# A change to a kernel

A Trainium2 kernel in Tile. Each change is traced through the code before it is run; then its result is given, and at the end why.

## The inputs

From the reference program:

~~~python
D_MODEL = 2048
BATCH = 1
SEQ = 256
DEPTH = 1
GRID_W = 64
WIN_H = 8
WIN_W = 16
Q_BLOCK = 128
HEAD_DIM = 128
NA_WIDTH = D_MODEL // 2
NA_HEADS = NA_WIDTH // HEAD_DIM
SSM_WIDTH = D_MODEL // 4
SSM_CH = 16
SSM_GROUPS = SSM_WIDTH // SSM_CH
SSM_STATE = 64
MEM_WIDTH = D_MODEL // 4
MEM_HEADS = 4
MEM_HEAD_DIM = MEM_WIDTH // MEM_HEADS
N_MEM = 256
MIX_WIDTH = NA_WIDTH + SSM_WIDTH + MEM_WIDTH
IN_WIDTH = 3 * NA_WIDTH + SSM_WIDTH + MEM_WIDTH
D_FF = 4 * D_MODEL
EPS = 1e-6
DT_MIN = 1e-3
DT_MAX = 1e-1
LAM_RE_MAX = -1e-4
kernel_name = "hybrid_natten_s5_memory_block"
_first_inputs = setup_inputs
_narrow_inputs = setup_inputs
~~~

The reference program's inputs, by name, type and shape:

~~~text
x: float32 [1, 256, 2048]
mem: float32 [1, 256, 2048]
norm_mix_pre: float32 [1, 2048]
w_in: float32 [1, 2048, 4096]
na_rpb: float32 [1, 8, 15, 31]
ssm_lam_re: float32 [1, 2, 32, 64]
ssm_lam_im: float32 [1, 2, 32, 64]
ssm_log_dt: float32 [1, 2, 32]
ssm_b_re: float32 [1, 2, 32, 64, 16]
ssm_b_im: float32 [1, 2, 32, 64, 16]
ssm_c_re: float32 [1, 2, 32, 16, 64]
ssm_c_im: float32 [1, 2, 32, 16, 64]
ssm_d: float32 [1, 32, 16]
w_glu: float32 [1, 512, 512]
b_glu: float32 [1, 512]
mem_norm: float32 [1, 2048]
w_mem_kv: float32 [1, 2048, 1024]
out_norm_na: float32 [1, 1024]
out_norm_ssm: float32 [1, 512]
out_norm_mem: float32 [1, 512]
w_out: float32 [1, 2048, 2048]
norm_mix_post: float32 [1, 2048]
norm_mlp_pre: float32 [1, 2048]
w_ff1: float32 [1, 2048, 8192]
w_ff2: float32 [1, 8192, 2048]
norm_mlp_post: float32 [1, 2048]
~~~

## The kernel

This version passes the check below. Parts that the changes do not touch are left out, as marked.

~~~python
import math
from contextlib import ExitStack
import numpy as np
import concourse.bass as bass
import concourse.tile as tile
from concourse import mybir
from concourse._compat import with_exitstack
from concourse.masks import make_identity
F32 = mybir.dt.float32
F32R = mybir.dt.float32r
I32 = mybir.dt.int32
AF = mybir.ActivationFunctionType
ALU = mybir.AluOpType
AX = mybir.AxisListType
PSUM = bass.MemoryType.PSUM
S = 256
D = 2048
KT = D // 128
DFF = 4 * D
GRID_W = 64
WIN_H = 8
WIN_W = 16
NAH = 8
MEMH = 4
EPS = 1e-6
LAM_RE_MAX = -1e-4
WSTEP, WROW = 576, 1248
NB = S // 4
LEV = 6
SCALE = 128 ** -0.5
MASKED = -3.0e38
WIN_K = 160
CH = 8
G1 = 6
HALF = DFF // 2 // 128
LASTK = 12
MARGIN = 200.0
LAG = (1200.0, 2600.0, 1600.0)
SH_V = 1e9
SH_G = 500.0
BACK_V, BACK_G, BACK_A, BACK_TREE = 2600.0, 4000.0, 3000.0, 1700.0
WARM0, WARM1 = 7, 10
SUM_LAG = 5000.0
LAM_BACK = 900.0
GLU_AT = 2
V_PRE, V_MEM, V_NA, V_SSM, V_MO, V_POST, V_MLP, V_BGLU, V_D, NV = 0, 16, 32, 40, 44, 48, 64, 80, 84, 88
def plan():
    p = []
    def k_outer(m, cols, rows=KT):
        for k in range(rows):
            p.extend((m, k, c) for c in cols)
    def out_outer(m, cols, ks):
        for c in cols:
            p.extend((m, k, c) for k in ks)
    k_outer("w_in", list(range(24, 28)) + list(range(28, 32)))
    k_outer("w_mem_kv", range(8), KT - 2)
    for cols in (range(4), range(4, 8)):
        for k in range(KT - 2, KT):
            p.extend(("w_mem_kv", k, c) for c in cols)
    for g in range(2):
        k_outer("w_in", range(16 + 4 * g, 20 + 4 * g))
        for h in range(4 * g, 4 * g + 4):
            out_outer("w_in", (h, 8 + h), range(KT))
    for ks in (range(12, 16), range(8), range(8, 12)):
        for o in range(4):
            if o == GLU_AT and len(ks) == 8:
                out_outer("w_glu", range(4), range(4))
            for k in ks:
                p.extend(("w_out", k, c) for c in range(4 * o, 4 * o + 4))
    for h in range(2):
        b = HALF * h
        if h == 0:
            k_outer("w_ff1", range(b, b + G1))
            out_outer("w_ff1", range(b + G1, b + HALF), range(KT))
        else:
            out_outer("w_ff1", range(b, b + HALF), range(KT))
        for o in range(4):
            for k in range(b, b + HALF):
                p.extend(("w_ff2", k, c) for c in range(4 * o, 4 * o + 4))
    assert len(p) % CH == 0
    return p
def stream(mats):
    p = plan()
    out = np.empty((len(p) // CH, 128, CH, 128), np.float32)
    flat = {n: w.reshape(w.shape[0] // 128, 128, w.shape[1] // 128, 128) for n, w in mats.items()}
    for i, (m, k, c) in enumerate(p):
        out[i // CH, :, i % CH, :] = flat[m][k, :, c, :]
    return out.reshape(len(p) // CH, 128, CH * 128)
@with_exitstack
def hybrid_kernel(ctx: ExitStack, tc: tile.TileContext, A: dict, out: bass.AP, dbg=None):
    nc = tc.nc
    ctx.enter_context(tc.manual_schedule())
    mult, add, sub = ALU.mult, ALU.add, ALU.subtract
    clk = dict(V=0.0, G=0.0, A=0.0, E=0.0)
    chain = [None, 0.0]
    def book(e, cost):
        t = max(clk[e], clk["E"])
        if chain[0] is not None and chain[0] != e:
            t = max(t, chain[1])
        clk[e] = t + cost
        if chain[0] is not None:
            chain[:] = [e, t + cost + MARGIN]
    class Engine:
        def __init__(self, e, raw):
            self.e, self.raw = e, raw
        def __getattr__(self, name):
            f = getattr(self.raw, name)
            e = self.e
            def call(o, *a, **kw):
                n = 1
                for d in o.shape[1:]:
                    n *= d
                if e == "E":
                    m = a[0].shape[-1]
                    if name == "transpose":
                        c = 110.0 if n == 128 else 50.0
                    elif a[0].dtype == F32R:
                        c = n * 0.4225
                    else:
                        c = max(n, 128) * 1.69 * (0.31 if m == 32 else 1.0 if m > 64 else 0.27) if n > 4 else 110.0
                elif name == "tensor_reduce":
                    c = 80 + 1.04 * a[0].shape[1] * a[0].shape[2]
                elif e == "A":
                    c = (205 + 0.83 * n + (80 if isinstance(kw.get("scale"), bass.AP) or "bias" in kw else 0)
                         + (186 if "accum_out" in kw else 0))
                elif e == "V":
                    c = (72 if n > 64 else 140) + n * {"tensor_copy": 0.52, "reciprocal": 8.0, "tensor_tensor_scan": 1.04,
                                   "tensor_scalar": 0.76, "memset": 0.3}.get(name, 1.04)
                else:
                    c = 155 + n * {"tensor_scalar": 0.9, "memset": 0.0, "tensor_copy": 1.6}.get(name, 2.1)
                if e == "V" and n > 64 and name == "tensor_tensor" and any(
                        abs(x.ap[-1][0]) >= 4 for x in (o, a[0]) if x.ap[-1][1] > 1):
                    c += 0.9 * n
                book(e, c)
                return f(o, *a, **kw)
            return call
    V, G, ACT, PE = (Engine(e, r) for e, r in zip("VGAE", (nc.vector, nc.gpsimd, nc.scalar, nc.tensor)))
    const = ctx.enter_context(tc.tile_pool(name="const", bufs=1))
    wpool = ctx.enter_context(tc.tile_pool(name="wpool", bufs=3))
    small = ctx.enter_context(tc.tile_pool(name="small", bufs=4))
    ps = ctx.enter_context(tc.tile_pool(name="ps", bufs=1, space=PSUM))
    def acc():
        return ps.tile([128, 512], F32, name="acc", tag="bank", bufs=6)
    def att():
        return ps.tile([128, 512], F32, name="att", tag="bank", bufs=6)
    def big():
        return ps.tile([128, 1024], F32, name="big", tag="big", bufs=1)
    def tt(eng, o, a, b, op):
        eng.tensor_tensor(o, a, b, op=op)
    def stt(o, a, s, b, op0, op1):
        V.scalar_tensor_tensor(o, a, s, b, op0=op0, op1=op1)
    def ts(o, a, s1, op0, s2=None, op1=None, eng=None):
        if op1 is None:
            (eng or V).tensor_scalar(o, a, s1, None, op0=op0)
        else:
            (eng or V).tensor_scalar(o, a, s1, s2, op0=op0, op1=op1)
    def act(o, i, f=AF.Copy, **kw):
        ACT.activation(o, i, f, **kw)
    def split_task(h, l, src, g):
        act(h, src, AF.Copy, scale=g)
        yield
        stt(l, src, g, h.bitcast(F32), mult, sub)
    def split(h, l, src, g):
        act(h, src, AF.Copy, scale=g)
        stt(l, src, g, h.bitcast(F32), mult, sub)
    BD2 = const.tile([128, 2, 6, 128], F32, name="BD2")
    V.memset(BD2.rearrange("p a b c -> p (a b c)"), 0.0)
    BD = BD2[:, 0]
    vecs = const.tile([128, NV], F32, name="vecs")
    nc.scalar.dma_start(vecs, A["vecs"])
    dummy = small.tile([128, 2], F32, name="dummy", bufs=1)
    act(dummy, BD[:, 0, 0:2], AF.Exp)
    lam = const.tile([128, 3, 32], F32, name="lam")
    nc.scalar.dma_start(lam, A["lam"])
    def keep_warm(p, n):
        for _ in range(n):
            PE.matmul(p[:, 0:128], BD[:, 0, :], BD[:, 1, :], start=True, stop=True, skip_group_check=True)
    keep_warm(acc(), WARM0)
    ident = const.tile([128, 128], F32, name="ident")
    make_identity(nc, ident)
    ones = const.tile([128, 2], F32, name="ones")
    G.memset(ones, 1.0)
    mhalf = const.tile([128, 2], F32, name="mhalf")
    G.memset(mhalf, -0.5)
    pmask = const.tile([128, 2], F32, name="pmask")
    V.tensor_reduce(pmask, ident.rearrange("p (a j c) -> p j a c", a=4, j=2), axis=AX.XY, op=add)
    def col(base, i=0):
        return vecs[:, base + i:base + i + 1]
    tasks = []
    BACK = dict(V=BACK_V, G=BACK_G, A=BACK_A, v=BACK_TREE)
    def spawn(gen, pri=1, uses="VA", after=None):
        i = sum(1 for t in tasks if t[0] <= pri)
        tasks.insert(i, [pri, gen, clk[after] + MARGIN + LAG[min(pri, 2)] if after else clk["E"], uses])
        return gen
    def live(gen):
        return any(t[1] is gen for t in tasks)
    def step(t):
        chain[:] = ["", clk["E"]]
        try:
            more = next(t[1])
            t[2] = (clk["E"] if more is True or not chain[0] else
                    chain[1] + (LAG[min(t[0], 2)] if more else LAG[0] if t[0] <= 1 else 0.0))
        except StopIteration:
            tasks[:] = [u for u in tasks if u is not t]
            more = False
        chain[0] = None
        return more is True
    no_tree = [False]
    def tick():
        for t in list(tasks):
            more = t[2] <= clk["E"] and not (no_tree[0] and t[3] == "v")
            while more and all(clk[e.upper()] - clk["E"] < BACK[e] for e in t[3]):
                more = step(t)
    def drain(g, enough=lambda: False):
        while live(g) and not enough():
            me = next(t for t in tasks if t[1] is g)
            was = dict(clk)
            clk["E"] = max(clk["E"], me[2])
            step(me)
            if clk == was:
                for t in list(tasks):
                    if t is not me:
                        step(t)
                if clk == was:
                    clk["E"] += 500.0
    def after(ns):
        t = clk["E"] + ns
        while clk["E"] < t:
            yield
    def wait_for(g):
        while live(g):
            yield
    def done(e):
        t = clk[e] + MARGIN
        while clk["E"] < t:
            yield
    wsrc = A["w"]
    NCHUNK = wsrc.shape[0]
    AHEAD, PREF = 2, 3
# ... lines 240 to 250 left out
    def cuts(c):
        return [0, 256, 512, CH * 128] if c == 0 else [0, CH * 128]
    def w_dma(upto):
        while W.nd <= min(upto, NCHUNK - 1):
            c = W.nd
            for f in before_dma.pop(c, ()):
                f()
            W.raw[c] = wpool.tile([128, CH * 128], F32, name="wraw", tag="wraw", bufs=3)
            for a, b in zip(cuts(c), cuts(c)[1:]):
                nc.sync.dma_start(W.raw[c][:, a:b], wsrc[c][:, a:b])
            W.nd += 1
    def conv_high(c):
        w_dma(c)
        for f in before_conv.pop(c, ()):
            f()
        keep = LASTK // 2 if c >= NCHUNK - LASTK // 2 else 0
        W.con[c] = tuple((hold[0] if keep else wpool).tile([128, CH * 128], F32R, name=n, tag=n, bufs=keep or 3)
                         for n in ("wh", "wl"))
        if c:
            act(W.con[c][0], W.raw[c])
    def conv_low(c):
        h, l = W.con[c]
        r = W.raw.pop(c)
        for a, b in zip(cuts(c), cuts(c)[1:]):
            if c == 0:
                act(h[:, a:b], r[:, a:b])
            tt(V, l[:, a:b], r[:, a:b], h[:, a:b].bitcast(F32), sub)
        W.end[c] = max(clk["A"], clk["V"])
        w_dma(c + PREF)
    def w_conv(upto):
        while W.nv <= min(upto, NCHUNK - 1):
            conv_high(W.nv)
            conv_low(W.nv)
            W.nv += 1
# ... lines 285 to 300 left out
    def mm3(o, wh, wl, xh, xl, start, stop):
        PE.matmul(o, wh, xh, start=start, stop=False, skip_group_check=True)
        PE.matmul(o, wh, xl, start=False, stop=False, skip_group_check=True)
        PE.matmul(o, wl, xh, start=False, stop=stop, skip_group_check=True)
    def mm_tok(o, fh, fl, wh, wl, start, stop):
        PE.matmul(o, fh, wh, start=start, stop=False, skip_group_check=True)
        PE.matmul(o, fh, wl, start=False, stop=False, skip_group_check=True)
        PE.matmul(o, fl, wh, start=False, stop=stop, skip_group_check=True)
    def rms(srcs, inv, name, bank=att, bcast=True, root=None, copy=True):
        v = small.tile([128, 2], F32, name="rv", tag="rv")
# ... lines 311 to 320 left out
        r = const.tile([128, 2], F32, name="rs_" + name)
        (root or rsqrt)(r, v)
        if not copy:
            keep_warm(p, WARM1)
# ... lines 325 to 334 left out
        b = const.tile([128, 256], F32, name="rb_" + name, tag="rb", bufs=3)
# ... lines 336 to 338 left out
    def run(g):
        while True:
            try:
                next(g)
            except StopIteration as e:
                return e.value
    def rsqrt(r, v):
        h = small.tile([128, 2], I32, name="rh", tag="rh")
        y = small.tile([128, 2], F32, name="ry", tag="ry")
        t = small.tile([128, 2], F32, name="rt", tag="rt")
        ts(h, v.bitcast(I32), 1, ALU.logical_shift_right)
        ts(y.bitcast(I32), h, -1.0, mult, 1597463007.0, add)
        ts(v, v, 0.5, mult)
        for i in range(3):
            tt(V, t, y, y, mult)
            stt(t, t, 1.0 if i < 2 else -1.0, v, mult, mult)
            stt(r if i == 2 else y, t, -1.5 if i < 2 else 1.5, y, add, mult)
    def rsqrt_pool(r, v):
        n = v.shape[1]
        y = small.tile([128, 2], F32, name="ry", tag="ry")[:, 0:n]
        t = small.tile([128, 2], F32, name="rt", tag="rt")[:, 0:n]
        tt(G, y, v, mhalf[:, 0:n], ALU.pow)
        tt(V, t, y, y, mult)
        stt(t, t, -0.5, v, mult, mult)
        stt(r, t, 1.5, y, add, mult)
    A1 = ExitStack()
    A2 = ExitStack()
    a1 = A1.enter_context(tc.tile_pool(name="a1", bufs=1, side="left"))
    a2 = A2.enter_context(tc.tile_pool(name="a2", bufs=1, side="right"))
    xH = a1.tile([128, KT, 256], F32R, name="xH", tag="x16", bufs=2)
    xL = a1.tile([128, KT, 256], F32R, name="xL", tag="x16", bufs=2)
    xst, mst = {}, {}
    sums = {}
    def x_in(k0, k1):
        q = k0 // 8
        if q not in xst:
            xst[q] = a2.tile([128, 8, 256], F32, name="xst", tag="AB", bufs=2)
        nc.sync.dma_start(xst[q][:, k0 - 8 * q:k1 - 8 * q, :], A["xT"][:, k0:k1, :])
    def m_in(q):
        mst[q] = a1.tile([128, 4, 256], F32, name="mst", tag="xst", bufs=2)
        nc.sync.dma_start(mst[q], A["memT"][:, 4 * q:4 * q + 4, :])
    def sumsq(name, src, eng=None, **kw):
        if name not in sums:
            sums[name] = a1.tile([128, 256], F32, name="sum_" + name, tag="sums", bufs=2)
            act(sums[name], src, AF.Square, **kw)
            return
        q = a1.tile([128, 256], F32, name="sq", tag="sq", bufs=2)
        act(q, src, AF.Square, **kw)
        tt(G, sums[name], sums[name], q, add)
    def x_prep(k):
        src = xst[k // 8][:, k % 8, :]
        split(xH[:, k, :], xL[:, k, :], src, col(V_PRE, k))
    tokst, part = {}, {}
    TOK = D // 2
    def tok_in(name, i):
        tokst[name, i] = a1.tile([128, TOK], F32, name="tokst", tag="v", bufs=2)
        t, h = i // 2, i % 2
        nc.sync.dma_start(tokst[name, i], A[name][:, t, h * TOK:(h + 1) * TOK])
    def tok_sum(name, i):
        if name not in part:
            part[name] = small.tile([128, 2, 2], F32, name="part_" + name, bufs=1)
        t, h = i // 2, i % 2
        q = tokst.pop((name, i))
        act(q, q, AF.Square, accum_out=part[name][:, t, h:h + 1])
    memS = {}
    def m_prep(k):
        src = mst[k // 4][:, k % 4, :]
        m = a1.tile([128, 2, 256], F32R, name="memS", tag="asb", bufs=4)
        memS[k] = m
        split(m[:, 0, :], m[:, 1, :], src, col(V_MEM, k))
    def at(table, c, f, *a):
        table.setdefault(c, []).append(lambda: f(*a))
    for k in range(KT):
        c = k if k < 2 else 1 + k // 2
# ... lines 413 to 425 left out
    def t32(name):
        return const.tile([128, 32], F32, name=name)
    lr, th, lbr, lbi, cfr, cfi = (t32(n) for n in ("lr", "th", "lbr", "lbi", "cfr", "cfi"))
    pw = a2.tile([128, LEV, 3, 32], F32, name="pw")
    def s32(name):
        return small.tile([128, 32], F32, name=name, tag=name, bufs=1)
    def gs(eng, o, a, s1, op0, s2=None, op1=None):
        if s2 is None and eng is G:
            s2, op1 = 0.0, add
        lam_ops[eng.e].append(lambda: ts(o, a, s1, op0, s2, op1, eng=eng))
    def gt(eng, o, a, b, op):
        lam_ops[eng.e].append(lambda: tt(eng, o, a, b, op))
    def gst(eng, o, a, c, b, op0, op1):
        if eng is V:
            lam_ops["V"].append(lambda: stt(o, a, c, b, op0, op1))
        else:
            u = s32("u")
            gs(G, u, a, c, op0)
            gt(G, o, u, b, op1)
    def horner(eng, p, x, cs):
        gs(eng, p, x, cs[0], mult)
        for c in cs[1:]:
            gst(eng, p, p, c, x, add, mult)
    def nearest(eng, k, x, f):
        gs(eng, k, x, f, mult, 12582912.0, add)
        gs(eng, k, k, -12582912.0, add)
    def minus(eng, r, x, k, parts):
        for i, c in enumerate(parts):
            gst(eng, r, k, -c, x if i == 0 else r, mult, add)
    def exp32(o, x):
        t, n, r = s32("et"), s32("ek"), s32("er")
        ni = small.tile([128, 32], I32, name="eni", tag="eni", bufs=1)
        gs(V, o, x, 88.0, ALU.min, -87.0, ALU.max)
        nearest(V, n, o, 1.4426950408889634)
        minus(V, r, o, n, (0.693359375, -2.12194440054690583e-4))
        gs(V, ni, n, 127.0, add, 8388608.0, mult)
        horner(V, t, r, [1.0 / math.factorial(i) for i in range(7, 0, -1)])
        gst(V, o, t, 1.0, ni.bitcast(F32), add, mult)
    lam_ops = dict(V=[], G=[])
    def lam_list():
        LR, LI, LD = lam[:, 0, :], lam[:, 1, :], lam[:, 2, :]
# ... lines 467 to 470 left out
        gt(V, th, LI, dt, mult)
        lam_ops["V"].append(lambda: spawn(lam_task("G"), 2, "G"))
        gs(V, lr, LR, LAM_RE_MAX, ALU.min)
        gt(V, mag, lr, dt, mult)
# ... lines 475 to 477 left out
        gt(V, den, den, dt, add)
        lam_ops["V"].append(lambda: V.reciprocal(den, den))
        lam_ops["V"].append(lambda: den_done.append(1))
        nearest(G, k, th, 2 / math.pi)
        minus(G, r, th, k, (1.5703125, 4.837512969970703125e-4, math.pi / 2 - 1.5703125 - 4.837512969970703125e-4))
# ... lines 483 to 512 left out
        gt(G, cfi, a, den, mult)
        lam_ops["G"].append(lambda: lam_done.append(1))
        pc, psn = lbr, lbi
        for l in range(-1, LEV):
# ... lines 517 to 524 left out
            pc, psn = a, b
        lam_ops["G"].append(lambda: pw_done.append(1))
    def lam_task(e):
        if e == "V":
            lam_list()
        else:
            yield from until(lambda: den_done)
        for f in lam_ops[e]:
            f()
            while clk[e] > clk["E"] + LAM_BACK:
                yield
    W0, CC, XS = {}, {}, {}
    def bcd(x, u0, n, k):
        return x[:, 8 * u0:8 * (u0 + n)][:, None, :, None].to_broadcast([128, 2, 8 * n, k])
    uT = a2.tile([128, 4, 256], F32, name="uT")
    U4 = a2.tile([128, 16, NB], F32, name="U4")
    loaded = {}
    def load_b(ut):
        W0[ut] = a2.tile([128, 2, 2, 4, 2, 16], F32, name="W0", tag="W0", bufs=2)
        raw = W0[ut].rearrange("p d c q j b -> p (d c q j b)")[:, 0:256]
        nc.sync.dma_start(raw, A["b"][:, ut])
        loaded[ut] = raw, clk["E"] + 6000.0
    def prep_b(ut):
        yield from until(lambda: ut in loaded and clk["E"] > loaded[ut][1])
        raw = loaded[ut][0]
        wf = a2.tile([128, WROW], F32, name="W", tag="W", bufs=1)
        def power(l):
            a, n = (3 - l) * 16, WSTEP + (2 * l - 3) * 16
            return (wf[:, a:a + 2 * n].rearrange("p (d x) -> p d x", d=2)[:, :, 0:512]
                    .rearrange("p d (n l b) -> p d n l b", n=8, l=4)[:, :, :, 0, :])
        par = a2.tile([128, 4, 2, 2, 4], F32, name="par", tag="par", bufs=1)
        for i, x in enumerate((cfr, cfi, lbr, lbi)):
            act(par[:, i], x[:, 8 * ut:8 * ut + 8].rearrange("p (d q) -> p d q", d=2)[:, :, None, :]
                .to_broadcast([128, 2, 2, 4]))
        yield from done("A")
        for l in range(4):
            o = power(l)
            src = power(l - 1) if l else raw.rearrange("p (d n b) -> p d n b", d=2, n=8)
            r_, i_ = (par[:, 2 * min(l, 1) + i].rearrange("p d c q -> p d (c q)")[:, :, :, None]
                      .to_broadcast([128, 2, 8, 16]) for i in range(2))
            t = a2.tile([128, 2, 8, 16], F32, name="pt", tag="pt", bufs=1)
            tt(V, t, src, i_, mult)
            tt(V, o, src, r_, mult)
            tt(V, o[:, :, 0:4], o[:, :, 0:4], t[:, :, 4:8], sub)
            tt(V, o[:, :, 4:8], o[:, :, 4:8], t[:, :, 0:4], add)
            yield True
        yield from done("V")
        for d in range(2):
            act(W0[ut][:, d].rearrange("p c q j b -> p (c q) j b"),
                power(0)[:, d][:, :, None, :].to_broadcast([128, 8, 2, 16]))
        w0_done.add(ut)
        if ut % 2 == 0:
            XS[ut // 2] = a2.tile([128, 2, 16, NB], F32, name="XS", tag="AB", bufs=2)
        yield from done("A")
        for d in range(2):
            wt = a2.tile([128, 2, 4, 64], F32, name="W1T", tag="W1T", bufs=2)
            p = att()
            for n in range(8):
                for j in range(2):
                    h = slice(64 * j, 64 * j + 64)
                    PE.matmul(p[h, 64 * n:64 * n + 64], wf[h, WSTEP * d + 64 * n:WSTEP * d + 64 * n + 64], ident[h, h],
                              start=True, stop=True, skip_group_check=True, tile_position=(64 * j, 64 * j))
            act(wt.rearrange("p c q m -> p (c q m)"), p)
            spawn(incr(ut, d, wt, clk["A"] + MARGIN + LAG[2]), 2, "A")
            yield True
    def incr(ut, d, wt, t0):
        yield from until(lambda: ssm_done and clk["E"] > t0 and (d == 0 or (ut, 0) in xs_part))
        p = att()
        X = p.rearrange("p (c q m) -> p c q m", c=2, q=4)
        for c in range(2):
            for q in range(4):
                for j in range(2):
                    h = slice(64 * j, 64 * j + 64)
                    PE.matmul(X[h, c, q, :], wt[h, c, q, :], U4[h, 4 * ut + q, :], start=True, stop=True,
                              skip_group_check=True, tile_position=(64 * j, 64 * j))
        c0 = 8 * (ut % 2) + 4 * d
        act(XS[ut // 2][:, :, c0:c0 + 4, ::-1 if d else 1], X)
        xs_part.add((ut, d))
        yield
    CCs = [a2.tile([128, 64, 32], F32, name="CC", tag=f"CC{i}") for i in range(2)]
    for t in CCs:
        G.memset(t.rearrange("p n b -> p (n b)"), 0.0)
    def prep_c(ut):
        cw = a2.tile([128, 4, 2, 8, 16], F32, name="Cw", tag="ps" if ut < 2 else "W", bufs=1)
        nc.sync.dma_start(cw[:, 0], A["c"][:, ut])
        yield from after(6000.0)
        act(cw[:, 0, 1], cw[:, 0, 1], AF.Copy, scale=-1.0)
        yield from done("A")
        for l in range(1, 4):
            C, L = cw[:, l - 1], cw[:, l]
            t = a2.tile([128, 2, 8, 16], F32, name="pt", tag="pt", bufs=1)
            tt(V, t, C, bcd(lbi, ut, 1, 16), mult)
            tt(V, L, C, bcd(lbr, ut, 1, 16), mult)
            tt(V, L[:, 0], L[:, 0], t[:, 1], add)
            tt(V, L[:, 1], L[:, 1], t[:, 0], sub)
            yield True
        yield from done("V")
        for j in range(2):
            h = slice(64 * j, 64 * j + 64)
            act(CCs[ut % 2][h, :, 16 * j:16 * j + 16], cw[h].rearrange("p l c q b -> p (l c q) b"))
        CC[ut] = CCs[ut % 2].rearrange("p (l c q) b -> p l c q b", l=4, c=2)
    def k0(ut):
        p = att()
        cc = CC[ut]
        for d in range(2):
# ... lines 630 to 635 left out
        BD = BD2[:, ut % 2]
# ... lines 637 to 643 left out
    def tree(g):
        X = XS[g]
        cols = slice(16 * g, 16 * g + 16)
        for up, l in [(1, l) for l in range(LEV)] + [(0, l) for l in range(LEV - 2, -1, -1)]:
            h = 1 << l
            d0 = 2 * h - 1 if up else 3 * h - 1
            n = len(range(d0, NB, 2 * h))
            dst, src = X[:, :, :, d0::2 * h], X[:, :, :, d0 - h:NB - h:2 * h]
            t = a2.tile([128, 2, 16, NB // 2], F32, name="ps", tag="ps", bufs=1)[:, :, :, 0:n]
            tt(V, t, src[:, ::-1], pw[:, l, 0:2, cols][:, :, :, None].to_broadcast([128, 2, 16, n]), mult)
# ... lines 654 to 660 left out
        yield from done("V")
    yg = U4.rearrange("p (u q) n -> p u (q n)", u=4)
    yHL = {}
    def ssm_out(ut):
        p = att()
        BD = BD2[:, ut % 2]
        for n, (m, i, k, o) in enumerate(((0, 0, 3, 0), (3, 1, 3, 1), (1, 0, 2, 1), (4, 2, 2, 1), (2, 0, 1, 2),
                                          (5, 3, 1, 1))):
            for q in range(4 if k == 1 else 1):
                r, pos = (slice(32 * q, 32 * q + 32), dict(tile_position=(0, 32 * q))) if k == 1 else (slice(0, 128), {})
                PE.matmul(p[r, o * NB:(o + k) * NB], BD[:, m, r], uT[:, ut, i * NB:(i + k) * NB], start=(n == 0),
                          stop=False, skip_group_check=True, **pos)
        H = XS[ut // 2]
        for i in range(4):
            for d in range(2):
                l = (i + 1) % 4 if d == 0 else (4 - i) % 4
                for c in range(2):
                    for q in range(4):
                        h = H[:, c, 8 * (ut % 2) + 4 * d + q, :]
                        if d == 0:
                            o0, h = (1, h[:, 0:NB - 1]) if l else (0, h)
                        else:
                            o0, h = (0, h[:, NB - 2::-1]) if l else (0, h[:, ::-1])
                        n = NB - 1 if l else NB
                        PE.matmul(p[32 * q:32 * q + 32, i * NB + o0:i * NB + o0 + n], CC[ut][:, l, c, 4 * d + q, :],
                                  h, start=False, stop=(i == 3 and d == 1 and c == 1), skip_group_check=True,
                                  tile_position=(0, 32 * q))
        y = uT[:, ut, :]
        t = a2.tile([128, 256], F32, name="gt", tag="gt", bufs=1)
        stt(y, y, col(V_D, ut), p[:, 0:256], mult, add)
# ... lines 691 to 698 left out
        yield
        yield from until(lambda: (3, 1) in xs_part)
        stt(yg[:, ut, :].rearrange("p (c r) -> p r c", c=16), t.rearrange("p (r c) -> p r c", c=16), 1.0,
            y.rearrange("p (r c) -> p r c", c=16), add, mult)
        if dbg:
            dbg(f"y{ut}", y)
        yield
    ssm_done = []
    prepc, k0s, trees, out_done, w0_done, xs_part = (set() for _ in range(6))
    lam_done, pw_done, den_done = [], [], []
    def until(f):
        while not f():
            yield
    def b_task():
        yield from until(lambda: lam_done)
        for ut in range(4):
            yield from prep_b(ut)
    def c_task():
        yield from until(lambda: lam_done)
        for ut in range(4):
            yield from until(lambda: ut < 2 or ut - 2 in out_done and (3, 1) in xs_part)
            yield from prep_c(ut)
            prepc.add(ut)
    def tree_task():
        for g in range(2):
            yield from until(lambda: pw_done and (2 * g + 1, 1) in xs_part and len(prepc) >= 2)
            yield from tree(g)
            trees.add(g)
    def k0_task():
        for ut in range(4):
            yield from until(lambda: ut in prepc and ut in w0_done and (ut < 2 or ut - 2 in out_done))
            yield from done("A")
            yield from after(LAG[2])
            yield from k0(ut)
            k0s.add(ut)
            if ut < 2:
                load_b(ut + 2)
    def ssm_task():
        for ut in range(4):
            yield from until(lambda: ut // 2 in trees and ut in k0s)
            yield from ssm_out(ut)
        yield from ssm_fin()
    def ssm_fin():
        yHL["H"] = a2.tile([128, 4, 256], F32R, name="yH", tag="AB", bufs=2)
        yHL["L"] = a2.tile([128, 4, 256], F32R, name="yL", tag="AB", bufs=2)
        half = const.tile([128, 1], F32, name="half")
        V.memset(half, 0.5)
        for ut in range(4):
            yield from split_task(yHL["H"][:, ut, :], yHL["L"][:, ut, :], yg[:, ut, :], half)
    def att_task(qk, vt, bias, hl, name, gcol):
        q, k = qk[:, 0, :], qk[:, 1, :]
        p = att()
        n = 256 if bias is None else WIN_K
        P = a1.tile([128, 2, 256], F32, name="P", tag="asb", bufs=4)
        if n < 256:
            G.memset(P[:, 0, n:256], 0.0)
        for t in range(2):
            PE.matmul(p[:, t * 256:t * 256 + n], q[:, t * 128:(t + 1) * 128], k[:, t * (256 - n):t * (256 - n) + n],
                      start=True, stop=True, skip_group_check=True)
        if bias is None:
            ts(P.rearrange("p a b -> p (a b)"), p, -SCALE, mult)
        else:
            stt(P[:, :, 0:n], p.rearrange("p (a b) -> p a b", a=2)[:, :, 0:n], -SCALE, bias, mult, sub)
        Pf = P.rearrange("p a b -> p (a b)")
        P = P[:, :, 0:n]
        mn = small.tile([128, 2], F32, name="mn", tag="mn")
        sm = small.tile([128, 2], F32, name="sm", tag="sm")
        V.tensor_reduce(mn, P, axis=AX.X, op=ALU.min)
        for t in range(2):
            act(P[:, t, :], P[:, t, :], AF.Exp, bias=mn[:, t:t + 1], scale=-1.0, accum_out=sm[:, t:t + 1])
        yield
        V.reciprocal(sm, sm)
        yield
        for t in range(2):
            act(P[:, t, :], P[:, t, :], AF.Copy, scale=sm[:, t:t + 1])
        yield PE
        p = att()
        for kt in range(2):
            for t in range(2):
                o, k0 = kt * n + t * 128, t * n + kt * 128
                PE.transpose(p[:, o:o + 128], Pf[:, k0:k0 + 128], ident)
        PT = a1.tile([128, 2, 256], F32, name="PT", tag="asb", bufs=4)
        PT = PT[:, :, 0:n]
        act(PT, p.rearrange("p (a b) -> p a b", a=2)[:, :, 0:n])
        yield PE
        p = att()
        for kt in range(2):
            PE.matmul(p[:, kt * (256 - n):kt * (256 - n) + n], vt[:, kt, :], PT[:, kt, :], start=(kt == 0),
                      stop=(kt == 1), skip_group_check=True)
        if gcol is None:
            act(hl, p[:, 0:256])
        else:
            act(hl[0], p[:, 0:256], AF.Copy, scale=gcol)
        sumsq(name, p[:, 0:256])
        yield
        if gcol is not None:
            stt(hl[1], p[:, 0:256], gcol, hl[0].bitcast(F32), mult, sub)
            yield
    for ut in range(2):
        at(before_dma, 5 + ut, load_b, ut)
    spawn(lam_task("V"), 2, "V")
    spawn(b_task(), 3, "VA")
    spawn(c_task(), 3, "VA")
    spawn(k0_task(), 3, "VA")
    spawn(tree_task(), 4, "v")
    st = spawn(ssm_task(), 5, "GA")
    st_rx = {}
    def rx_task():
        st_rx["t"], st_rx["b"] = yield from rms(part["xt"], 1.0 / D, "x")
    pu = big()
    pq = [att(), att()]
    def g0out(o):
        return pu[:, o * 256:(o + 1) * 256] if o < 4 else pq[(o - 4) // 2][:, (o % 2) * 256:(o % 2) * 256 + 256]
    for k in range(KT):
        if k == 13:
            rx = spawn(rx_task(), pri=1)
        for o in range(8):
            wh, wl = take(1)
            mm3(g0out(o), wh, wl, xH[:, k, :], xL[:, k, :], start=(k == 0 and o % 2 == 0), stop=(k == KT - 1))
    qkm = a1.tile([128, MEMH, 2, 256], F32, name="qkm")
    drain(rx)
    def g0_evac():
        b = st_rx["b"]
        for j in range(2):
            tt(V, qkm[:, 2 * j:2 * j + 2, 0, :], pq[j].rearrange("p (a b) -> p a b", a=2),
               b[:, None, :].to_broadcast([128, 2, 256]), mult)
        yield
        for u in range(4):
            tt(V, uT[:, u].rearrange("p (r c) -> p c r", c=16),
               pu[:, u * 256:(u + 1) * 256].rearrange("p (c r) -> p c r", c=16), b.rearrange("p (c r) -> p c r", c=16),
               mult)
        yield
        for q in range(4):
            for j in range(2):
                for i in range(4):
                    r = 64 * j + 16 * i
                    nc.sync.dma_start(U4[r:r + 16, q:16:4, :],
                                      uT[32 * q + 16 * j:32 * q + 16 * j + 16, :, i * NB:(i + 1) * NB])
        yield from after(6000.0)
        ssm_done.append(1)
        if dbg:
            dbg("uT", uT.rearrange("p a b -> p (a b)"))
        yield
    ge = spawn(g0_evac(), pri=1)
    def rm_task():
        st_rx["mt"], st_rx["mb"] = yield from rms(part["mt"], 1.0 / D, "m")
    pk = [acc(), acc()]
    pv = [acc(), acc()]
    def mem_k(k):
        for o in range(4):
            wh, wl = take(1)
            m = memS[k]
            mm3(pk[o // 2][:, (o % 2) * 256:(o % 2) * 256 + 256], wh, wl, m[:, 0, :], m[:, 1, :],
                start=(k == 0 and o % 2 == 0), stop=(k == KT - 1))
    def mem_v(k):
        wh, wl = take(4)
        m = memS[k]
        for t in range(2):
            s = slice(t * 128, (t + 1) * 128)
            mm_tok(pv[t], m[:, 0, s], m[:, 1, s], wh, wl, start=(k == 0), stop=(k == KT - 1))
    for k in range(KT):
        if k == 10:
            rm = spawn(rm_task(), pri=1)
        if k < KT - 2:
            mem_k(k)
            mem_v(k)
    for f in (mem_k, mem_v):
        for k in range(KT - 2, KT):
            f(k)
    drain(ge)
    drain(rm)
    pool_share[0] = True
    mixm = a1.tile([128, 2, MEMH, 256], F32R, name="mixm", tag="mix")
    yna = a1.tile([128, NAH, 256], F32, name="yna")
    rsX, rbX = st_rx["t"], st_rx["b"]
    memt = []
    vm = a1.tile([128, 2, 512], F32, name="v", tag="v", bufs=2)
    for j in range(2):
        tt(V, qkm[:, 2 * j:2 * j + 2, 1, :], pk[j].rearrange("p (a b) -> p a b", a=2),
           st_rx["mb"][:, None, :].to_broadcast([128, 2, 256]), mult)
    for t in range(2):
        act(vm[:, t, :], pv[t], AF.Copy, scale=st_rx["mt"][:, t:t + 1])
    def mem_task():
        for h in range(MEMH):
            yield from att_task(qkm[:, h], vm[:, :, h * 128:(h + 1) * 128], None, (mixm[:, 0, h, :], mixm[:, 1, h, :]),
                                "mo", col(V_MO, h))
        yield from after(SUM_LAG)
        st_rx["mo"], _ = yield from rms([sums["mo"]], 1.0 / 512, "mo", bcast=False)
    mt = spawn(mem_task(), pri=1, after="V")
    naT = []
    biasT = {}
    def load_bias(h):
        biasT[h] = a1.tile([128, 2, WIN_K], F32, name="bias", tag="xst", bufs=2)
        nc.sync.dma_start(biasT[h], A["bias"][h])
    for g in range(2):
        pv2 = [acc(), acc()]
        for k in range(KT):
            wh, wl = take(4)
            for t in range(2):
                s = slice(t * 128, (t + 1) * 128)
                mm_tok(pv2[t], xH[:, k, s], xL[:, k, s], wh, wl, start=(k == 0), stop=(k == KT - 1))
        vt = a1.tile([128, 2, 512], F32, name="v", tag="v", bufs=2)
        for t in range(2):
            act(vt[:, t, :], pv2[t], AF.Copy, scale=rsX[:, t:t + 1])
        for h in range(4 * g, 4 * g + 4):
            load_bias(h)
            pp = acc()
            for j in range(2):
                for k in range(KT):
                    no_tree[0] = j == 1 and k >= KT - CH
                    wh, wl = take(1)
                    mm3(pp[:, j * 256:(j + 1) * 256], wh, wl, xH[:, k, :], xL[:, k, :], start=(k == 0),
                        stop=(k == KT - 1))
            no_tree[0] = False
            qk = a1.tile([128, 2, 256], F32, name="qk", tag="qk", bufs=2)
            tt(V, qk, pp.rearrange("p (a b) -> p a b", a=2), rbX[:, None, :].to_broadcast([128, 2, 256]), mult)
            hh = h % 4
            naT.append(spawn(att_task(qk, vt[:, :, hh * 128:(hh + 1) * 128], biasT[h], yna[:, h, :], "na", None),
                             pri=1, after="V"))
    drain(mt)
    acc1 = a1.tile([128, 2, D], F32, name="acc1", tag="x16", bufs=2)
    mixn = a1.tile([128, 2, NAH, 256], F32R, name="mixn", tag="x16", bufs=2)
    na_done = set()
    def na_fin():
        for h in range(NAH):
            yield from wait_for(naT[h])
            yield from split_task(mixn[:, 0, h, :], mixn[:, 1, h, :], yna[:, h, :], col(V_NA, h))
            na_done.add(h)
    def na_rms():
        yield from wait_for(nf)
        yield from after(SUM_LAG)
        st_rx["na"], _ = yield from rms([sums["na"]], 1.0 / 1024, "na", bcast=False)
    nf = spawn(na_fin(), pri=1)
    nr = spawn(na_rms(), pri=1)
    def out_group(mh, ml, n, ready=lambda k: None):
        po = [acc(), acc()]
        for k in range(n):
            ready(k)
            wh, wl = take(4)
            for t in range(2):
                s = slice(t * 128, (t + 1) * 128)
                mm_tok(po[t], mh[:, k, s], ml[:, k, s], wh, wl, start=(k == 0), stop=(k == n - 1))
        return po
    def quarter(o):
        return slice(o * 512, (o + 1) * 512)
    for o in range(4):
        po = out_group(mixm[:, 0], mixm[:, 1], 4)
        for t in range(2):
            act(acc1[:, t, quarter(o)], po[t], AF.Copy, scale=st_rx["mo"][:, t:t + 1])
    mixs = {}
    def head(h):
        drain(nf, lambda: h in na_done)
    def glu():
        yH, yL = yHL["H"], yHL["L"]
        pz = [acc(), acc()]
        for o in range(4):
            for k in range(4):
                wh, wl = take(1)
                mm3(pz[o // 2][:, (o % 2) * 256:(o % 2) * 256 + 256], wh, wl, yH[:, k, :], yL[:, k, :],
                    start=(k == 0), stop=(k == 3))
        def fin():
            hb = const.tile([128, 4], F32, name="hb")
            ts(hb, vecs[:, V_BGLU:V_BGLU + 4], 0.5, mult)
            g4 = const.tile([128, 4], F32, name="g4")
            ts(g4, vecs[:, V_SSM:V_SSM + 4], 0.25, mult)
            m = a1.tile([128, 2, 4, 256], F32R, name="mixs", tag="mix")
            mixs["H"], mixs["L"] = m[:, 0], m[:, 1]
            for o in range(4):
                t = a2.tile([128, 256], F32, name="gt", tag="gt", bufs=1)
# ... lines 968 to 974 left out
            if dbg:
                dbg("ys", yg.rearrange("p a b -> p (a b)"))
        return spawn(fin(), pri=0)
    def post1(o, po):
        yield from wait_for(nr)
        for t in range(2):
            a = acc1[:, t, quarter(o)]
            stt(a, po[t], st_rx["na"][:, t:t + 1], a, mult, add)
        yield
    gl = None
    for o in range(4):
# ... lines 986 to 988 left out
        if o == 2:
            drain(nr)
        p1 = spawn(post1(o, out_group(mixn[:, 0], mixn[:, 1], NAH, head)), 1)
    drain(p1)
    drain(gl)
    A2.close()
    X1 = ExitStack()
    x1 = X1.enter_context(tc.tile_pool(name="xp", bufs=1, side="right")).tile([128, 2, D], F32, name="x1")
    def load_x1(o, t):
        nc.sync.dma_start(x1[:, t, quarter(o)], A["xt"][:, t, quarter(o)])
    for i in range(8):
        if i < 2:
# ... lines 1001 to 1004 left out
    s1 = small.tile([128, 2, 4], F32, name="s1", bufs=1)
    gpost = {}
    def load_post(o):
        gpost[o] = a1.tile([128, 512], F32, name="gpost", tag="xst", bufs=2)
        nc.sync.dma_start(gpost[o], A["post"][:, quarter(o)].to_broadcast([128, 512]))
    for o in range(2):
        load_post(o)
    r1, v1 = (small.tile([128, 2], F32, name=n, bufs=1) for n in ("r1", "v1"))
    def evac2(t, c, p):
        a = acc1[:, t, c]
        stt(a, p, st_rx["s"][:, t:t + 1], a, mult, add)
    def square2(t, c, total):
        a = acc1[:, t, c]
        q = a1.tile([128, 512], F32, name="sq2", tag="asb", bufs=4)[:, c.start % 512:(c.stop - 1) % 512 + 1]
        act(q, a, AF.Square, accum_out=total)
    def post2(o, po):
        for t in range(2):
            evac2(t, quarter(o), po[t])
        yield
        for t in range(2):
            square2(t, quarter(o), s1[:, t, o:o + 1])
            a = acc1[:, t, quarter(o)]
            tt(G, a, a, gpost[o], mult)
        if o < 2:
            load_post(o + 2)
        yield
    pt = []
    for o in range(3):
        po = out_group(mixs["H"], mixs["L"], 4)
        pt.append(spawn(post2(o, po), 1))
    W.cap = W.cur + 2
    ws = [take(4) for _ in range(4)]
    sx = small.tile([128, 1], F32, name="sx", bufs=1)
    parts = ((0, slice(1536, 2048), s1[:, 0, 3:4]), (1, slice(1536, 1792), s1[:, 1, 3:4]), (1, slice(1792, 2048), sx))
    pl = []
    for t, c, _ in parts:
# ... lines 1041 to 1043 left out
        for k, (wh, wl) in enumerate(ws):
            mm_tok(p[:, b], mixs["H"][:, k, s], mixs["L"][:, k, s], wh[:, b], wl[:, b], start=(k == 0), stop=(k == 3))
        pl.append(p[:, b])
    for g in pt:
        drain(g)
# ... lines 1049 to 1054 left out
    V.tensor_reduce(v1, s1, axis=AX.X, op=add)
# ... lines 1056 to 1058 left out
    B = ExitStack()
    bp = B.enter_context(tc.tile_pool(name="bp", bufs=1, side="right"))
    hs = bp.tile([128, KT, 2, 256], F32R, name="hs")
    hT = {}
    def x1_part(c):
        for t in range(2):
            if c.stop <= 256:
                stt(x1[:, t, c], acc1[:, t, c], r1[:, t:t + 1], x1[:, t, c], mult, add)
            else:
                if c.start >= 1536:
                    stt(acc1[:, t, c], acc1[:, t, c], r1[:, t:t + 1], gpost[3][:, c.start - 1536:c.stop - 1536], mult, mult)
                else:
                    act(acc1[:, t, c], acc1[:, t, c], AF.Copy, scale=r1[:, t:t + 1])
                tt(G, x1[:, t, c], x1[:, t, c], acc1[:, t, c], add)
    def h_turn(k):
        p = att()
        for t in range(2):
            PE.transpose(p[:, t * 128:(t + 1) * 128], x1[:, t, k * 128:(k + 1) * 128], ident)
        hT[k] = p
    def h_high(k):
        act(hs[:, k, 0, :], hT[k][:, 0:256], AF.Copy, scale=col(V_MLP, k))
    def h_low(k):
        stt(hs[:, k, 1, :], hT[k][:, 0:256], col(V_MLP, k), hs[:, k, 0, :].bitcast(F32), mult, sub)
    def h_prep(k):
        h_turn(k)
        h_high(k)
        h_low(k)
    def ff1(p, wh, wl, k, start, stop):
        PE.matmul(p[:, 0:512], wh, hs[:, k].rearrange("p a b -> p (a b)"), start=start, stop=False,
                  skip_group_check=True)
        PE.matmul(p[:, 256:512], wl, hs[:, k, 0, :], start=False, stop=stop, skip_group_check=True)
# ... lines 1090 to 1106 left out
    for k in range(KT):
# ... lines 1108 to 1110 left out
        for o in range(G1):
            wh, wl = take(1)
            if k == 0:
                PE.matmul(pg[o][:, 0:256], wh, hs[:, k, 0, :], start=True, stop=False, skip_group_check=True)
                low.append((wh, wl))
            else:
                ff1(pg[o], wh, wl, k, False, k == KT - 1)
# ... lines 1118 to 1125 left out
    C = ExitStack()
    cp = C.enter_context(tc.tile_pool(name="cp", bufs=1, side="left"))
    fH = cp.tile([128, HALF, 256], F32R, name="fH", tag="fH")
    fL = cp.tile([128, HALF, 256], F32R, name="fL", tag="fL")
    facc = cp.tile([128, 2, D], F32, name="facc")
    g3t = {}
    def load_g3(o):
        g3t[o] = cp.tile([128, 512], F32, name="g3", tag="g3", bufs=2)
        nc.sync.dma_start(g3t[o], A["g3"][:, o * 512:(o + 1) * 512].to_broadcast([128, 512]))
    fs = small.tile([128, 2, 4], F32, name="fs", bufs=1)
    def f_evac(p, o):
        r, f = (cp.tile([128, 512], F32, name=n, tag=n, bufs=2)[:, 0:256] for n in ("fr", "ff"))
        act(r, p[:, 0:256])
        tt(V, r, r, p[:, 256:512], add)
        stt(f, r, 0.0, r, ALU.max, mult)
        yield
        act(fH[:, o, :], f)
        tt(V, fL[:, o, :], f, fH[:, o, :].bitcast(F32), sub)
    def g1_evac():
        for o in range(G1):
            yield from f_evac(pg[o], o)
            yield
    s3 = small.tile([128, 2, 4], F32, name="s3", bufs=1)
    def x1_task():
        for o in range(4):
            for t in range(2):
                q = cp.tile([128, 512], F32, name="ff", tag="ff", bufs=2)
                act(q, x1[:, t, quarter(o)], AF.Square, accum_out=s3[:, t, o:o + 1])
            yield
        V.tensor_reduce(vb, s3, axis=AX.X, op=add)
        ts(vb, vb, 1.0 / D, mult, EPS, add)
        rsqrt_pool(rt, vb)
    rt, r22, r24, vb, v, y, tn, r = (small.tile([128, 2], F32, name=n, bufs=1)
                                 for n in ("rt2", "r22", "r24", "vb", "fv", "fy", "ft", "fr2"))
    def fin_pre():
        load_g3(3)
        tt(V, r22, rt, rt, mult)
        stt(r24, r22, 1.0 / D, r22, mult, mult)
        V.tensor_reduce(vb, fs[:, :, 0:3], axis=AX.X, op=add)
        tt(V, vb, vb, r24, mult)
        ts(vb, vb, EPS, add)
    def fin(t, p):
        s = slice(t, t + 1)
        f, q = (cp.tile([128, 512], F32, name=n, tag=n, bufs=2) for n in ("fr", "ff"))
# ... lines 1170 to 1177 left out
        for o in range(4):
            c = slice(o * 512, (o + 1) * 512)
            stt(facc[:, t, c], facc[:, t, c] if o < 3 else f, r[:, s], x1[:, t, c], mult, add)
            nc.sync.dma_start(out[t, :, c], facc[:, t, c])
    fe = []
    ge = spawn(g1_evac(), 2)
    for half in range(2):
        o0 = G1 if half == 0 else 0
        for o in range(o0, HALF):
# ... lines 1187 to 1191 left out
            for k in range(KT):
                wh, wl = take(1)
                ff1(pp, wh, wl, k, k == 0, k == KT - 1)
            fe.append(spawn(f_evac(pp, o), 1))
        drain(fe[-1])
        if half == 0:
            xt = spawn(x1_task(), 3, "VA")
        else:
            drain(xt)
            B.close()
            E = ExitStack()
            hold.append(E.enter_context(tc.tile_pool(name="hp", bufs=1, side="right")))
        for o in range(4):
# ... lines 1205 to 1212 left out
            held = {}
            s0, s1 = o < 3 or half == 0, o < 3 or half == 1
            for k in range(HALF):
                wh, wl = take(4)
# ... lines 1217 to 1230 left out
            if o < 3:
                for t in range(2):
                    if half == 0:
                        act(facc[:, t, c], po[t])
                    else:
                        tt(V, facc[:, t, c], po[t], facc[:, t, c], add)
                        q = cp.tile([128, 512], F32, name="ff", tag="ff", bufs=2)
                        act(q, facc[:, t, c], AF.Square, accum_out=fs[:, t, o:o + 1])
                        tt(G, facc[:, t, c], facc[:, t, c], g3t[o][:, :], mult)
        if half == 0:
            fH = cp.tile([128, HALF, 256], F32R, name="fH", tag="fH")
            fL = cp.tile([128, HALF, 256], F32R, name="fL", tag="fL")
# ... lines 1243 to 1245 left out
PERM = np.arange(S).reshape(4, 16, 4).transpose(1, 2, 0).reshape(S)
assert GRID_W == 64
def arrange(inputs):
    I = {k: np.asarray(v) for k, v in inputs.items()}
    f = lambda n: I[n][0]
    def fmajor(a):
        return np.ascontiguousarray(a.T.reshape(KT, 128, a.shape[0]).transpose(1, 0, 2))
    def cols(v):
        return v.reshape(-1, 128).T
    A = {}
# ... lines 1256 to 1265 left out
    def per_state(v):
        return v.reshape(2, 4, 4, 2, 64).transpose(3, 4, 1, 0, 2).reshape(128, 32)
# ... lines 1268 to 1270 left out
    def blocks(re, im, axis):
        return np.stack([a.reshape(2, 4, 4, 2, 64, 16).transpose(3, 4, 1, 0, 2, 5).reshape(128, 4, 2, 4, 16)
                         for a in (re, im)], axis=axis)
# ... lines 1274 to 1292 left out
def kernel(**inputs):
# ... lines 1294 to 1297 left out
    A = {k[3:-5]: nc.dram_tensor(k, v.shape, mybir.dt.from_np(v.dtype), kind="ExternalInput").ap()
         for k, v in arrays.items()}
    out = nc.dram_tensor("out_0_dram", (2, 128, D), F32, kind="ExternalOutput").ap()
# ... lines 1301 to 1308 left out
~~~

## The check

Each version is built for the chip and then run in the instruction-level simulator with its race detector on. The run must end, and the outputs must be finite and agree with the reference within bounds. A version can fail by a data race, a semaphore race, a deadlock, NaN or inf, wrong values, a read of memory that it has not written, or a refusal by the build. The simulator fills memory that was never written with NaN and refuses most reads of bytes that still belong to an earlier tile. Tile gives a tile its slot at its first write; tiles of one tag take their slots in the order in which the code first writes them, while other ready work may be reordered; a deadlock over slots is found when the kernel is built. The race detector takes semaphore waits and drains, with what follows from them, as order. Queue order serves between TensorE's matmuls and transposes, except in the row-tile case below; on another engine it does not order a compute instruction's write after an earlier compute instruction's read, whatever the distance. It also counts as data races, when nothing orders them, two engines on one PSUM bank and 32-partition quadrant, reads included; two matmuls from different row tiles of one tiling mode into one bank and quadrant; and two Pool instructions in which different Q7 cores both read or both write the same 16 partitions, the cores being counted from each operand's start partition. A wait on an engine's compute instruction covers its earlier compute instructions. Most reads of SBUF or PSUM bytes last written under another tensor's name are refused, padding included.

## Change 1, to the kernel above

~~~diff
--- before.py
+++ after.py
@@ -40,6 +40,7 @@
 SH_G = 500.0
 BACK_V, BACK_G, BACK_A, BACK_TREE = 2600.0, 4000.0, 3000.0, 1700.0
 WARM0, WARM1 = 7, 10
+SHIFT_LAG = 14000.0
 SUM_LAG = 5000.0
 LAM_BACK = 900.0
 GLU_AT = 2
@@ -139,6 +140,7 @@
     wpool = ctx.enter_context(tc.tile_pool(name="wpool", bufs=3))
     small = ctx.enter_context(tc.tile_pool(name="small", bufs=4))
     ps = ctx.enter_context(tc.tile_pool(name="ps", bufs=1, space=PSUM))
+    dram = ctx.enter_context(tc.tile_pool(name="dram", bufs=1, space=bass.MemoryType.DRAM))
     def acc():
         return ps.tile([128, 512], F32, name="acc", tag="bank", bufs=6)
     def att():
@@ -576,8 +578,9 @@
         if ut % 2 == 0:
             XS[ut // 2] = a2.tile([128, 2, 16, NB], F32, name="XS", tag="AB", bufs=2)
         yield from done("A")
+        yield from until(lambda: ut < 2 or (ut - 2, 1) in xs_part)
         for d in range(2):
-            wt = a2.tile([128, 2, 4, 64], F32, name="W1T", tag="W1T", bufs=2)
+            wt = a2.tile([128, 2, 4, 64], F32, name="W1T", tag="W1T", bufs=4)
             p = att()
             for n in range(8):
                 for j in range(2):
@@ -817,6 +820,17 @@
             mm3(g0out(o), wh, wl, xH[:, k, :], xL[:, k, :], start=(k == 0 and o % 2 == 0), stop=(k == KT - 1))
     qkm = a1.tile([128, MEMH, 2, 256], F32, name="qkm")
     drain(rx)
+    def shift():
+        ud = dram.tile([128, 16, NB], F32, name="ud")
+        for q in range(4):
+            for j in range(2):
+                r = 32 * q + 16 * j
+                nc.sync.dma_start(ud[64 * j:64 * j + 64, q:16:4, :].rearrange("(i b) u n -> b u i n", i=4),
+                                  uT[r:r + 16].rearrange("p u (i n) -> p u i n", i=4))
+                yield from after(1300.0)
+        nc.sync.dma_start(U4, ud)
+        yield from after(SHIFT_LAG)
+        ssm_done.append(1)
     def g0_evac():
         b = st_rx["b"]
         for j in range(2):
@@ -828,14 +842,7 @@
                pu[:, u * 256:(u + 1) * 256].rearrange("p (c r) -> p c r", c=16), b.rearrange("p (c r) -> p c r", c=16),
                mult)
         yield
-        for q in range(4):
-            for j in range(2):
-                for i in range(4):
-                    r = 64 * j + 16 * i
-                    nc.sync.dma_start(U4[r:r + 16, q:16:4, :],
-                                      uT[32 * q + 16 * j:32 * q + 16 * j + 16, :, i * NB:(i + 1) * NB])
-        yield from after(6000.0)
-        ssm_done.append(1)
+        spawn(shift(), 2, "V")
         if dbg:
             dbg("uT", uT.rearrange("p a b -> p (a b)"))
         yield
@@ -914,7 +921,7 @@
             tt(V, qk, pp.rearrange("p (a b) -> p a b", a=2), rbX[:, None, :].to_broadcast([128, 2, 256]), mult)
             hh = h % 4
             naT.append(spawn(att_task(qk, vt[:, :, hh * 128:(hh + 1) * 128], biasT[h], yna[:, h, :], "na", None),
-                             pri=1, after="V"))
+                             pri=1 if h < 6 else 0, after="V"))
     drain(mt)
     acc1 = a1.tile([128, 2, D], F32, name="acc1", tag="x16", bufs=2)
     mixn = a1.tile([128, 2, NAH, 256], F32R, name="mixn", tag="x16", bufs=2)
~~~

### Trace

1. Hunks in order.
- `SHIFT_LAG = 14000.0`: a new constant.
- `dram` pool, bufs=1, DRAM space.
- `prep_b`: a new wait `until(lambda: ut < 2 or (ut - 2, 1) in xs_part)`; tag "W1T" in `a2` goes from 2 to 4 slots, tile [128, 2, 4, 64] F32.
- `shift()`: DRAM tile `ud` [128, 16, 64], eight DMAs `uT` to `ud`, one DMA `ud` to `U4`, then `ssm_done` after 14000 ns.
- `g0_evac`: 32 SBUF-to-SBUF DMAs, `after(6000.0)` and `ssm_done.append(1)` give way to `spawn(shift(), 2, "V")`.
- `att_task` spawns: priority 0 for h = 6, 7.

2. Does `shift` put the same values in `U4`? Old: `U4[64j+16i+b, q+4u, n] = uT[32q+16j+b, u, 64i+n]`. New destination: `ud[64j:64j+64, q:16:4, :]` under "(i b) u n -> b u i n" addresses row 64j+16i+b, column q+4u, element n. New source: `uT[r:r+16]` with r = 32q+16j under "p u (i n) -> p u i n" gives partition r+b, u, 64i+n. Both shapes are [16, 4, 4, 64]. For q=0, j=0: partitions 0–15 go to rows 0–63, columns 0,4,8,12. For q=2, j=1: partitions 80–95 go to rows 64–127, columns 2,6,10,14. For q=3, j=1: partitions 112–127 go to rows 64–127, columns 3,7,11,15. The eight DMAs cover all 128×16×64 elements once, so `dma_start(U4, ud)` reads only written bytes and the map matches.

3. Are the patterns legal? The Trainium skill, "DMA: Bandwidth & Descriptors", warns that an SBUF-side pattern takes partitions from dim 0 only, and that blocking belongs on the DRAM side. Here the SBUF side has partitions in dim 0 and a contiguous 1024-element row. The DRAM side has steps b=1024, u=256, i=16384, n=1: four dims, 256-byte runs, 256 runs per DMA, no cast, no repeated element. Whether the builder accepts these four dims as written: the Trainium skill does not say.

4. Is the DRAM round trip ordered? The same page states that a shared queue does not order a DMA read after a DMA write. `ud` is a pool tile, so Tile tracks the eight writes and the read, and emits the semaphore waits from program order. All eight writes are traced before the read inside one generator.

5. What ordered the readers of `U4` and the overwrite of `uT`? `incr` waits on `ssm_done`, which is appended after `dma_start(U4, ud)` is traced. `ssm_out` overwrites `uT` through `stt(y, y, col(V_D, ut), ...)`; it needs `trees`, which needs `xs_part`, which needs `ssm_done`. The write of `yg` (a view of `U4`) stands behind `until(lambda: (3, 1) in xs_part)`; `incr(ut, 1)` needs `(ut, 0)`, and step 7 shows that (3,1) follows (1,1). `drain(ge)` no longer covers the shift, but nothing after it reads `U4` without the flag.

6. Does `shift` run? `spawn` inserts it with `uses="V"`; `tick` steps it while the V backlog is below `BACK_V`. In `drain`, a step that leaves `clk` unchanged steps all other tasks and then adds 500 ns. `after` therefore ends. `ssm_done` now comes about 8×1300+14000 = 24400 ns after `g0_evac`, against 6000 ns before, so the state-space chain moves about 18 µs later in program order.

7. Do the four W1T slots hold with the late flag? Before `ssm_done`, `prep_b(0)` writes slots 0,1 and `prep_b(1)` slots 2,3. `prep_b(2)` waits for (0,1), which implies (0,0), so both readers of ut=0 are traced before its two writes. `prep_b(3)` waits for (1,1) in the same way. At most four tiles are live. No flag cycle arises: `incr(0,·)` and `incr(1,·)` depend only on `ssm_done`, time and, for d = 1, `(ut, 0) in xs_part`. (3,1) follows `prep_b(3)`, which follows all of `prep_b(2)`; `incr(2,·)` has the earlier `t0` and the earlier list place among equal priorities, so it is traced first.

8. Does the new wait block other tags? `prep_b(2)` waits holding `wf` (tag "W", bufs=1), whose last readers are the matmuls after the wait. `prep_c(2)` takes tag "W" only after `(3, 1) in xs_part`, when both later `wf` tiles have been read. `load_b(2)` follows `k0(0)`, which needs `w0_done`, added before the wait. Tag "AB": the `xst` tiles, then XS[0], XS[1], then yH, yL in `ssm_fin` after all four `ssm_out`; the order of first writes is unchanged.

9. Space. W1T is 2×4×64×4 = 2048 bytes a slot, so `a2` grows by 4096 bytes per partition. Printed tiles live in that phase, in KiB: `wpool` 3×3×4 = 36; `a1`: x16 32, xst 8, sums 2, sq 2, v 8, asb 8, qkm 8, mix 8, yna 8, qk 4 = 88; `a2`: AB 16, pw 2.25, uT 4, U4 4, W0 4, W 4.875, par 0.25, pt 1, W1T 8, CC 16, ps 4, gt 1 = 65.4; `const`: BD2 6, rb 3, ident 0.5, vecs, lam and six t32 about 1.5 = 11. The sum is about 200.4, plus the `small` pool and unprinted tiles. The Trainium skill, "SBUF — State Buffer", gives about 208 KiB usable. The printed part leaves about 7 KiB; the `small` tiles of `lam_list` are left out, so the exact total cannot be formed.

10. PSUM tag "bank", 6 slots. Each `att()` in `incr` and `prep_b` is written and read within one step. `ssm_out` holds its bank up to `stt(y, ...)` in the same step; later lines are left out. Those that wait for `ssm_done`, directly or through `xs_part` (not `prep_b(0)` and `prep_b(1)`), now likely fall in the neighbourhood-attention loop, where the main line holds `pv2` (2) or `pp` (1). `att_task` holds one bank across a yield only in its last stage with `gcol`; otherwise its reads are traced in the step that writes. The count stays below the four-bank `pk`/`pv` phase in which `incr` could run before.

11. Priority 0 for h = 6, 7. It changes list place and lag only: `LAG[0]`. Tag "asb" has 4 slots; a task holds P across yields and takes PT at the step that ends P. Tag "qk" and the bias ("xst", 2 slots) are read in the first step. `sumsq("na")` is a sum begun by whichever head comes first. `na_fin` takes heads through `wait_for(naT[h])` in order, and `na_rms` waits for `nf`. Heads are spaced by 96 matmuls of 256 columns, about 10 µs on the model clock, so few overlap; `take` is left out.

12. The wait on the state-space task before `glu` lies in lines left out (986–988); `glu` reads `yHL["H"]`, set by `ssm_fin`.

13. Weighing. No fault is certain. The possible ones are a refusal for space after 4 KiB more (step 9) or for the four-dim DRAM pattern (step 3), then a slot deadlock from the shifted trace order. The riskiest new access is `dma_start(U4, ud)`, closed by full coverage in step 2 and the tracked tile, with `ssm_done.append(1)` after it; the slot reuse is closed by `until(lambda: ut < 2 or (ut - 2, 1) in xs_part)`. The forecast is a pass.

Verdict before the run: it passes the check (chance of passing: 66 in 100).

### Result

The version passed the check. It also gave the right result on a Trainium2 chip.

## Why change 1 passed

A near version deadlocked:

~~~text
DeadlockException: Deadlock detected!
Tile W1T_1503 (needed by I-1521, InstActivation from kernel.py::136) is waiting for a slot of tag 'W1T' (without tag= or offset=, a tile's tag is its name) of pool 'a2' (bufs=2); all of that tag's slots are held by W1T_1205, W1T_1224.
Tile att_1589 (needed by I-1590, InstMatmult from kernel.py::136) is waiting for a slot of tag 'bank' of pool 'ps' (bufs=6); all of that tag's slots are held by acc_1554, acc_1555, acc_853, acc_854, att_1504, att_1523.
[cut]
~~~

From that version to this one:

~~~diff
--- before.py
+++ after.py
@@ -579,6 +579,7 @@
             XS[ut // 2] = a2.tile([128, 2, 16, NB], F32, name="XS", tag="AB", bufs=2)
         yield from done("A")
+        yield from until(lambda: ut < 2 or (ut - 2, 1) in xs_part)
         for d in range(2):
-            wt = a2.tile([128, 2, 4, 64], F32, name="W1T", tag="W1T", bufs=2)
+            wt = a2.tile([128, 2, 4, 64], F32, name="W1T", tag="W1T", bufs=4)
             p = att()
             for n in range(8):
~~~

The weak place is tag "W1T". A `wt` tile is freed only after `incr` reads it, and `incr` waits on `ssm_done`, which `shift` now sets about 8×1300+14000 = 24400 ns into its run, where `g0_evac` set it 6000 ns after its DMAs.

The near version kept `bufs=2` without the wait. The message shows W1T_1503 waiting on slots held by W1T_1205 and W1T_1224, likely the two tiles of `prep_b(0)`. The blocked activation is likely `act(wt.rearrange(...), p)`, the only reader of its `att()` bank, so that bank stays held. All six "bank" slots are then taken (four acc, att_1504, att_1523), and att_1589, likely the `p = att()` of `incr`, gets none, so the W1T tiles are never freed.

The rule comes from the message and the check: a tile's first write waits for a free slot of its tag, in code order. With `bufs=4`, ut = 0, 1 fit before `ssm_done`. `until(lambda: ut < 2 or (ut - 2, 1) in xs_part)` traces the readers of ut − 2 before ut allocates. Either line alone: not run.

The original kernel also has `bufs=2`; likely the earlier flag let `incr(0, ·)` be traced before `prep_b(1)` allocated. No wait in the printed code enforced that order.

The trace in hindsight. Step 7 decided it: four slots plus the new wait bound the live W1T tiles. It did not note that a stalled W1T write pins a "bank" slot, which closes the near version's cycle. Step 10 counts banks by trace step, which is no bound when a write stalls: the near version's message shows four `acc` and two `att` tiles held at once.

Step 11 is false in "spaced by 96 matmuls of 256 columns, about 10 µs": that holds within a group; between h = 3 and h = 4 the `pv2` loop adds 16×2×3 = 96 matmuls of 512 columns, about 31 µs in all. Step 6 is inexact on `drain`: the 500 ns are added only if `clk` is still unchanged after the other tasks have been stepped.

The pass settles the space doubt (step 9) and the four-dim DRAM pattern (step 3); the chip run also gave the right result. Steps 9, 10, 11 and 12 rested partly on left-out lines; "so few overlap" was an estimate.

To carry over. When a change delays the flag that a tile's reader waits on, count how many tiles of that tag are first written before the reader is traced, against `bufs`. Also check which PSUM slot a stalled write keeps held and whether the freeing reader needs one.
